# A change to a kernel

A Trainium2 kernel in raw Bass. Each change is traced through the code before it is run; then its result is given, and at the end why.

## The inputs

From the reference program:

~~~python
D_MODEL = 1024
BATCH = 1
SEQ = 1024
DEPTH = 1
DEC_BATCH = 8
DEC_SEQ = 1
PAST_LEN = 8192
PAGE_SIZE = 128
E_CONV = D_MODEL
E_POOL = D_MODEL
CONV_WIDTH = 31
CONV_BUF = CONV_WIDTH - 1
POOL_WINDOWS = (2, 4, 8, 16)
N_POOL_GROUPS = len(POOL_WINDOWS)
POOL_GROUP = E_POOL // N_POOL_GROUPS
POOL_BUF = max(POOL_WINDOWS) - 1
N_BRANCH = 2
D_IN = 3 * E_CONV + 2 * E_POOL + N_BRANCH * D_MODEL
RMS_EPS = 1e-6
LN_EPS = 1e-5
kernel_name = "conv_pool_gated_hybrid_step"
_drawn_inputs = setup_inputs
def setup_inputs(seed: int = 0) -> dict:
    key = jax.random.key(seed)
    ks = jax.random.split(key, 24)
    f32 = jnp.float32
    nrm = lambda k, s, sc: jax.random.normal(k, s, f32) * sc
    return {
        "x_prompt": nrm(ks[0], (BATCH, SEQ, D_MODEL), 1.0),
        "x_sample": nrm(ks[1], (DEC_BATCH, DEC_SEQ, D_MODEL), 1.0),
        "state_conv": nrm(ks[2], (DEPTH, DEC_BATCH, CONV_BUF, E_CONV), 1.0),
        "state_pool": nrm(ks[3], (DEPTH, DEC_BATCH, POOL_BUF, E_POOL), 1.0),
        "c_prompt": nrm(ks[4], (BATCH, D_MODEL), 1.0),
        "c_sample": nrm(ks[5], (DEC_BATCH, D_MODEL), 1.0),
        "w_ada": nrm(ks[6], (DEPTH, D_MODEL, 3 * D_MODEL), 0.5 * D_MODEL ** -0.5),
        "b_ada": nrm(ks[7], (DEPTH, 3 * D_MODEL), 0.01),
        "g_norm": 1.0 + nrm(ks[8], (DEPTH, D_MODEL), 0.02),
        "w_in": nrm(ks[9], (DEPTH, D_MODEL, D_IN), D_MODEL ** -0.5),
        "w_dw": nrm(ks[10], (DEPTH, CONV_WIDTH, E_CONV), CONV_WIDTH ** -0.5),
        "b_dw": nrm(ks[11], (DEPTH, E_CONV), 0.01),
        "ln_g": 1.0 + nrm(ks[12], (DEPTH, E_CONV), 0.02),
        "ln_b": nrm(ks[13], (DEPTH, E_CONV), 0.01),
        "w_a_out": nrm(ks[14], (DEPTH, E_CONV, D_MODEL), E_CONV ** -0.5),
        "w_grp": nrm(ks[15], (DEPTH, N_POOL_GROUPS, POOL_GROUP, POOL_GROUP), POOL_GROUP ** -0.5),
        "pool_scale": 1.0 + nrm(ks[16], (DEPTH, E_POOL), 0.1),
        "w_b_out": nrm(ks[17], (DEPTH, E_POOL, D_MODEL), E_POOL ** -0.5),
        "w_out": nrm(ks[18], (DEPTH, D_MODEL, D_MODEL), D_MODEL ** -0.5),
        "g_final": 1.0 + nrm(ks[19], (D_MODEL,), 0.02),
    }
def setup_inputs(seed=0):
    import zlib
    import numpy as np
    out = dict(_drawn_inputs(seed))
    spreads = {}
    factors = {'b_ada': 4.135,
     'g_norm': 2.839,
     'b_dw': 8.0,
     'ln_g': 8.0,
     'ln_b': 8.0,
     'pool_scale': 5.896,
     'g_final': 2.836}
    for name, (base, spread) in spreads.items():
        noise = np.random.default_rng([zlib.crc32(name.encode()), seed]).standard_normal(out[name].shape)
        drawn = base * np.exp(spread * noise) if base else spread * noise
        out[name] = __import__('jax').numpy.asarray(drawn.astype(out[name].dtype))
    for name, factor in factors.items():
        out[name] = (out[name] * factor).astype(out[name].dtype)
    return out
~~~

## The kernel

This version passes the check below. Parts that the changes do not touch are left out, as marked.

~~~python
from contextlib import ExitStack
import concourse.bass as bass
from concourse import mybir
F32 = mybir.dt.float32
F32R = mybir.dt.float32r
ACT = mybir.ActivationFunctionType
ALU = mybir.AluOpType
AX_X = mybir.AxisListType.X
P = 128
D = 1024
SEQ = 1024
NSAMP = 8
TOK = SEQ + NSAMP
CHUNKS = 3
CW = TOK // CHUNKS
KT = D // P
# ... lines 17 to 25 left out
QUAD = 32
QUADS = P // QUAD
QCOLS = TOK // QUADS
TOKBS = 4
TOKB = CW // TOKBS
# ... lines 31 to 41 left out
JOB_OUT = JOB_A + KT
# ... lines 43 to 54 left out
FIRST_PAIR_BLOCK = len(FIRST_JOBS)
# ... lines 56 to 83 left out
T_OF = {"P6": 0, "P7": 1, "P5": 2, "P4": 3}
# ... lines 85 to 178 left out
TAP0_AT = {GV_AT[form][g] + 2: (g, x) for g in range(PAIRS) for x, form in enumerate(("P3", "P4")) if (g, x) != (0, 0)}
# ... lines 180 to 187 left out
WARM_ADA = 2
WARM_TURN = 3
WARM_FIRST = 4
WARM_FINAL = 6
# ... lines 192 to 198 stand in the diff
N_POOLC = DOUBLINGS + 1 + 2 * POOL_MAX
def lo_count(s):
    return 2 + s + 1 if s < JOB_B else s + 1
def raw_count(s):
    return 16 * (s // 2 + 1) if s < JOB_B else 16 * (s // 2)
def build(nc, t):
    with ExitStack() as ctx:
# ... lines 206 to 214 left out
        hf = at("hf", [2 * KT, TOK], F32, zone_h)
        gr = at("gr", [2 * KT, TOK], F32R, zone_g)
        gf = at("gf", [2 * KT, TOK], F32, zone_g)
        bf = at("bf", [KT, TOK], F32, zone_b)
# ... lines 219 to 267 left out
        ones = one[:].broadcast_to([P, P])
# ... lines 269 to 278 left out
        sq_sum = stage_hi[:, 0, :]
        x_rstd = stage_hi[:, 0, 0:QCOLS]
        row_rstd = stage_hi[:, 1, :]
        full_a = stage_hi[:, 1, :]
        G_NORM, LN_G, LN_B, G_FINAL = range(4)
        ps8 = ctx.enter_context(nc.psum_tensor("ps8", [P, 8, 512], F32))
        ps = ps8[:, 0:6, :].rearrange("p (s c) t -> p s c t", s=2)
        aux = ps8[:, 6:8, :]
# ... lines 287 to 303 left out
        def out_t(form, part, full=False):
# ... lines 305 to 334 left out
        def cols(c):
            return slice(c * CW, (c + 1) * CW)
        def sem(name):
            return ctx.enter_context(nc.semaphore(name))
# ... lines 339 to 342 left out
        ada_loaded = [[sem(f"ada_loaded{i}_{half}") for half in range(2)] for i in range(4)]
# ... lines 344 to 361 left out
        out_stored = sem("out_stored")
# ... lines 363 to 435 left out
        x_new_ready = sem("x_new_ready")
        x_new_squared = sem("x_new_squared")
        x_new_summed = sem("x_new_summed")
        x_new_added = sem("x_new_added")
        f_var_done = sem("f_var_done")
        f_std_ready = sem("f_std_ready")
        f_inverse_ready = sem("f_inverse_ready")
# ... lines 443 to 448 stand in the diff
        def _(sp):
            for n in range(4):
                sp.dma_start(bf[:, 2 * n:2 * n + 2, :], t["x_t"][:, 2 * n:2 * n + 2, :]).then_inc(x_loaded[n], 16)
            for s in range(2):
                sp.dma_start(w_raw[:, s, 0:FORM_COLS], t["w_main"][s][:, 0:FORM_COLS]).then_inc(first_half_loaded[s], 16)
            for q in range(4):
                for half in range(2):
                    k = slice(half * KT // 2, (half + 1) * KT // 2)
# ... lines 457 to 502 left out
            lower, upper = slice(0, FORM_COLS), slice(FORM_COLS, 2 * FORM_COLS)
            for q in range(LAST):
# ... lines 505 to 510 left out
                m0 = FIRST_PAIR_BLOCK + 2 * n
# ... lines 512 to 514 left out
                elif form == "P1":
                    sp.dma_start(raw5[:, q % RAW_SLOTS, :], t["w_main"][m0][:, lower]).then_inc(raw_loaded[q % RAW_SLOTS], 16)
                elif form == "P2":
                    sp.dma_start(raw5[:, q % RAW_SLOTS, :], t["w_main"][m0][:, upper]).then_inc(raw_loaded[q % RAW_SLOTS], 16)
                elif form == "P4":
                    sp.dma_start(raw5[:, q % RAW_SLOTS, :], t["w_main"][m0 + 1][:, upper]).then_inc(raw_loaded[q % RAW_SLOTS], 16)
# ... lines 521 to 554 left out
            sp.dma_start(hf[:, KT:KT + 2, :], t["sig_b"][:, 0:2]).then_inc(sigb_loaded[0], 16)
# ... lines 556 to 560 left out
            for n in range(4):
                if n == 3:
                    sp.wait_ge(y_free, 16 * PAIRS)
                rows = slice(2 * n, 2 * n + 2)
                sp.dma_start(bf[:, rows, :], t["y_conv"][:, rows]).then_inc(y_loaded[n], 16)
            for n in range(1, 4):
                rows = slice(2 * n, 2 * n + 2)
                sp.dma_start(hf[:, KT + 2 * n:KT + 2 * n + 2, :], t["sig_b"][:, rows]).then_inc(sigb_loaded[n], 16)
# ... lines 569 to 571 left out
            sp.dma_start(hf[:, 0:KT, :], t["silu_z"]).then_inc(siluz_loaded, 16)
# ... lines 573 to 612 left out
            sp.wait_ge(x_new_ready, 1)
            load_x(2)
            sp.wait_ge(x_new_ready, 2)
# ... lines 616 to 618 left out
            sp.wait_ge(x_new_ready, 3)
            load_x(5)
            sp.wait_ge(x_new_ready, 4)
            load_x(4)
            sp.wait_ge(item_lo, OUT_SPLIT + 12)
            sp.dma_start(w_raw[:, 1, :], t["w_main"][MAIN_B + JOBS - 1 - JOB_B]).then_inc(raw_full[1], 16)
            sp.wait_ge(item_done, LAST + OUT_AT["P6", OUT_B] + 1)
            load_x(6)
# ... lines 627 to 636 stand in the diff
            first = FIRST_PAIR_BLOCK + 4 * c if c < N // 2 else MAIN_B + 2 * KT + OUT_TILE[OUT_A]
            tiles0, tiles1 = (t["w_main"][first + x:first + 4:2].rearrange("a p c -> p a c") for x in range(2))
            return tiles0[:, :, 0:FORM_COLS], tiles0[:, :, FORM_COLS:], tiles1[:, :, 0:FORM_COLS], tiles1[:, :, FORM_COLS:]
        def sum_output(c, n):
            return t["w_sums"][2 * c:2 * c + 2, n].rearrange("a p c -> p a c")
        @block.gpsimd
        def _(pool):
# ... lines 644 to 648 left out
            def add_row(r):
# ... lines 650 to 652 left out
                pool.dma_start(row_mean[:], t["y_conv"][:, r, :], accum_op=ALU.add).then_inc(mean_added, 16)
            def sum_phase(c, k):
# ... lines 655 to 661 left out
                if k == 1:
# ... lines 663 to 668 left out
                    pool.dma_start(s1, a22, accum_op=ALU.add).then_inc(added, 16)
                    pool.dma_start(s3, a11, accum_op=ALU.add).then_inc(added, 16)
# ... lines 671 to 673 left out
                if k == 3:
                    pool.wait_ge(copied, copies + 16)
                    pool.dma_start(s2, a11, accum_op=ALU.add).then_inc(added, 16)
# ... lines 677 to 679 left out
                if k == 5:
                    pool.wait_ge(copied, copies + 32)
                    pool.dma_start(s4, a12, accum_op=ALU.add).then_inc(added, 16)
            pool.wait_ge(ada_loaded[3][1], 16)
            for step in range(3 * SUM_CHUNKS + 3):
                c, k = step // 3, step % 3
                if c >= 1:
                    sum_phase(c - 1, 3 + k)
                if c < SUM_CHUNKS:
# ... lines 689 to 694 stand in the diff
                quad = slice(k % QUADS * QUAD, (k % QUADS + 1) * QUAD)
                return nc.tensor.matmul(bank[quad, :], c_act[:, k, :], w[:, k, :], start=(k < QUADS), stop=(k >= KT - QUADS),
                                        tile_position=(0, k % QUADS * QUAD))
            def modulation_turn(bank, rows):
# ... lines 699 to 707 stand in the diff
                if q == 2:
                    pe.wait_ge(x_std_ready, 1)
                if q == 3:
                    pe.wait_ge(ada_mod_done, 2)
                for half in range(2):
                    pe.wait_ge(ada_loaded[q][half], 16)
                    for k in range(half * KT // 2, (half + 1) * KT // 2):
                        last = modulation_product(ada_bank[q], k, ada_raw[:, q, :, :])
                    if (q, half) == (0, 0):
                        keep_warm(WARM_ADA)
                        spread_rstd()
                last.then_inc(ada_done, 1)
# ... lines 720 to 722 left out
            def square_sums(e):
                for g in range(QUADS):
                    quad = slice(g * QUAD, (g + 1) * QUAD)
                    last = nc.tensor.matmul(x_sums[quad, :], one[:].broadcast_to([P, QUAD]), hf[:, e, g * QCOLS:(g + 1) * QCOLS],
                                            start=(e == 0), stop=(e == KT - 1), tile_position=(0, g * QUAD))
                return last
            def spread_rstd():
                pe.wait_ge(x_inverse_ready, 1)
                for g in range(QUADS):
                    nc.tensor.matmul(rstd_bank[g], eye[:, g * QUAD:g * QUAD + 1].broadcast_to([P, P]), x_rstd,
                                     start=True, stop=True).then_inc(x_spread, 1)
            def token_sums(out, row, done):
                nc.tensor.matmul(out, ones, row, start=True, stop=True).then_inc(done, 1)
            pe.wait_ge(ones_ready, 1)
            keep_warm(WARM_SUMS)
            for e in range(KT):
                pe.wait_ge(x_squared, e + 1)
                last = square_sums(e)
                if e < KT - 1:
                    keep_warm(WARM_TILE)
            last.then_inc(x_var_done, 1)
            keep_warm(WARM_SPREAD)
            pe.wait_ge(small_loaded, 64)
            def k_step(s_par, k, w_cols, rhs_hi, rhs_lo, n_k, chunks=range(CHUNKS)):
                wh = w_hi[:, s_par, w_cols]
                wl = w_lo[:, s_par, w_cols]
                for c in chunks:
                    out = ps[:, s_par, c, 0:CW]
                    nc.tensor.matmul(out, wh, rhs_hi[:, cols(c)], start=(k == 0), stop=False)
                    nc.tensor.matmul(out, wh, rhs_lo[:, cols(c)], start=False, stop=False)
                for c in chunks:
                    last = nc.tensor.matmul(ps[:, s_par, c, 0:CW], wl, rhs_hi[:, cols(c)], start=False, stop=(k == n_k - 1))
                return last
            def h_step(i, k):
                return k_step(i % 2, k, slice(k * P, (k + 1) * P), hr[:, k, :], hr[:, KT + k, :], KT)
            def first_job(s):
                pe.wait_ge(w_lo_done, lo_count(s))
                pe.wait_ge(act_evac, s - 1)
                for k in range(KT):
                    last = h_step(s, k)
                last.then_inc(pe_done, 1)
# ... lines 764 to 791 left out
            for i in range(2):
                for k in range(together, KT):
                    if i == 0:
                        pe.wait_ge(h_lo_done, k + 1)
                    last = h_step(i, k)
                last.then_inc(pe_done, 1)
            for s in range(2, JOB_B):
                first_job(s)
            def block_product(q, bank, x_hi, x_lo, n_k=KH, start=False):
                wh, wl = ring(q)
                for k in range(n_k):
# ... lines 803 to 809 left out
                    for c in range(2):
                        t_cols = slice(c * QW, (c + 1) * QW)
                        last = nc.tensor.matmul(bank[:, c, :], wl[:, w_cols], x_hi[:, k, t_cols], start=False, stop=(k == n_k - 1),
                                                skip_group_check=True)
                return last
            def t_product(q, bank, form, start=False):
# ... lines 816 to 818 left out
                block_product(q, bank, tr[:, j, 0], tr[:, j, 1], start=start).then_inc(item_done, 1)
# ... lines 820 to 860 left out
            def job(s_par, hi, lo, after_k=None, before_k=None):
                for k in range(KT):
                    if before_k:
                        before_k(k)
                    last = k_step(s_par, k, slice(k * P, (k + 1) * P), hi[k], lo[k], KT)
                    if after_k:
                        after_k(k)
                last.then_inc(pe_done, 1)
# ... lines 869 to 902 left out
            for s in range(JOB_B, JOB_B + 2):
                for k in range(KH, KT):
                    pe.wait_ge(b_lo_done, k + 1)
                    last = b_step(s, k)
# ... lines 907 to 910 left out
                last.then_inc(pe_done, 1)
# ... lines 912 to 922 left out
            def gate_chunk(n):
                pe.wait_ge(gate_loaded, 16 * (n + 1))
                for k in range(KT):
                    last = modulation_product(aux[:, n, :], k, gate_raw)
                last.then_inc(gate_done, 1)
            def gate_turn(n):
                pe.wait_ge(gate_rows_ready, n + 1)
                modulation_turn(aux[:, n, :], gate_rows).then_inc(gate_turned, 1)
# ... lines 931 to 940 left out
            m_hi, m_lo = [gr[:, k, :] for k in range(KT)], [gr[:, KT + k, :] for k in range(KT)]
            single(JOB_OUT, m_hi, m_lo, before_k=lambda k: pe.wait_ge(m_lo_done, k + 1))
            single(JOB_OUT + 1, m_hi, m_lo)
            def out_t_product(i, bank, form, n, start=False):
                if n == OUT_A:
                    pe.wait_ge(t_lo_done, 4 + OUT_T_LO.index(form) + 1)
                block_product(OUT_SPLIT + i, bank, out_t(form, 0), out_t(form, 1), start=start).then_inc(item_done, 1)
            for i, (form, n) in enumerate(OUT_ITEMS):
# ... lines 949 to 966 left out
                    out_t_product(i, bank_a(n), form, n)
                if form == "P5":
                    pe.wait_ge(c12_out, n)
                    out_t_product(i, bank_c, form, n, start=True)
# ... lines 971 to 977 stand in the diff
            def spread(c):
                pe.wait_ge(eye_loaded, 16)
                pe.wait_ge(f_inverse_ready, c)
                for b in range(TOKBS):
                    column = tok_rstd[0:TOKB, c * TOKBS + b:c * TOKBS + b + 1]
                    last = nc.tensor.matmul(aux[:, c % 2, b * TOKB:(b + 1) * TOKB], column.broadcast_to([TOKB, P]),
                                            eye_end[0:TOKB, 0:TOKB], start=True, stop=True)
                last.then_inc(f_spread, 1)
            def last_product(c, s, after_k={}):
                for k in range(KT):
                    if c == 0 and s == JOBS - 1 and k == 0:
                        pe.wait_ge(w_lo_done, lo_count(FIRST_STRASSEN))
                        pe.wait_ge(c21_out, OUT_B + 1)
# ... lines 991 to 997 stand in the diff
            def sums_0():
                pe.wait_ge(c12_out, OUT_B + 1)
                pe.wait_ge(x_new_summed, 1)
                token_sums(aux[:, 0, 0:CW], sq_sum[:, cols(0)], f_var_done)
            def sums_1():
                pe.wait_ge(x_new_summed, 2)
                token_columns(1, [sq_sum])
            last_product(0, JOBS - 1)
            last_product(0, JOBS - 2)
            last_product(1, JOBS - 1, {SUMS_0_AT: sums_0})
            last_product(1, JOBS - 2)
# ... lines 1009 to 1015 stand in the diff
            token_columns(2, [sq_sum, bf[:, KT - 2, :]])
            spread(2)
        @block.scalar
        def _(act):
            def split_hi(slot, n, loaded):
                act.wait_ge(raw_full[slot], loaded)
                nc.scalar.activation(w_hi[:, slot, 0:n], w_raw[:, slot, 0:n], ACT.Copy).then_inc(w_hi_done, 1)
# ... lines 1023 to 1029 left out
            def ada_out(q):
# ... lines 1031 to 1033 left out
                nc.scalar.activation(ada_rows[:, q % 2, :], ada_bank[q], ACT.Copy).then_inc(ada_rows_ready, 1)
            def h_hi(e):
                q, j = e // 2, e % 2
                act.wait_ge(h_scaled, e + 1)
                nc.scalar.activation(hr[:, e, 0:SEQ], bf[:, e, 0:SEQ], ACT.Identity, bias=mod[:, q, j, 0:1]).then_inc(h_hi_done, 1)
                if j == 0:
                    act.wait_ge(h_samples_ready, q + 1)
                    nc.scalar.activation(hr[:, e:e + 2, SEQ:TOK], bf[:, e:e + 2, SEQ:TOK], ACT.Copy).then_inc(h_samples_hi, 1)
            def h_full(e):
                act.wait_ge(h_lo_done, e + 1)
                nc.scalar.activation(bf[:, e, 0:SEQ], bf[:, e, 0:SEQ], ACT.Identity, bias=mod[:, e // 2, e % 2, 0:1]).then_inc(h_full_done, 1)
            def first_split(s, half):
                n = slice(half * KT * P // 2, (half + 1) * KT * P // 2)
                act.wait_ge((raw_full if half else first_half_loaded)[s], 16)
                nc.scalar.activation(w_hi[:, s, n], w_raw[:, s, n], ACT.Copy).then_inc(w_hi_done, 1)
            for e in range(KT):
                act.wait_ge(x_loaded[e // 2], 16)
                nc.scalar.activation(hf[:, e, :], bf[:, e, :], ACT.Square).then_inc(x_squared, 1)
# ... lines 1052 to 1058 left out
            for g in range(2):
                act.wait_ge(x_spread, g + 1)
                nc.scalar.activation(row_rstd[:, g * QCOLS:(g + 1) * QCOLS], rstd_bank[g], ACT.Copy).then_inc(rstd_copied, 1)
# ... lines 1062 to 1087 left out
            def item_split(q):
# ... lines 1089 to 1102 left out
                nc.scalar.activation(ring(q)[0][:, 0:n], raw5[:, raw_slot(q), 0:n], ACT.Copy).then_inc(item_hi, 1)
# ... lines 1104 to 1107 left out
            for form in ("P6", "P7", "P5", "P4"):
                act.wait_ge(t_summed, 3 if form == "P6" else 4)
                nc.scalar.activation(tr[:, T_OF[form], 0], tf[:, T_OF[form], 1], ACT.Copy).then_inc(t_hi_done, 1)
# ... lines 1111 to 1138 left out
            def b_split_hi(e):
                if e < 6:
                    act.wait_ge(b_loaded[e], 16)
                    nc.scalar.activation(gr[:, B_HI[e], :], gf[:, B_LO[e], :], ACT.Copy).then_inc(b_hi_done, 1)
                else:
                    act.wait_ge(mix_out, 2 * PAIRS)
                    nc.scalar.activation(gr[:, B_HI[e], :], stage_lo[:, e - 6, :], ACT.Copy).then_inc(b_hi_done, 1)
            for slot in range(1, LAST + 1):
# ... lines 1147 to 1149 left out
                if form == "P1":
# ... lines 1151 to 1154 left out
                    nc.scalar.activation(bank_b, bank_a(n), ACT.Copy).then_inc(seeded, 1)
                if form == "P6":
                    if n:
                        act.wait_ge(c12_out, n)
                    nc.scalar.activation(halves(u2[:]), bank_a(n), ACT.Copy).then_inc(u2_ready, 1)
                if form == "P7":
                    if n:
                        act.wait_ge(c22_out, n)
                    nc.scalar.activation(halves(u3[:]), bank_a(n), ACT.Copy).then_inc(u3_ready, 1)
# ... lines 1164 to 1185 left out
                if slot in POOL_HI_AT:
                    g, x = POOL_HI_AT[slot]
                    act.wait_ge(p_ready, 2 * g + x + 1)
                    nc.scalar.activation(pool_p[:, x, :], sig[:, x, :], ACT.Copy).then_inc(p_hi_done, 1)
# ... lines 1190 to 1211 left out
            for c in range(CHUNKS):
                act.wait_ge(mean_done, c + 1)
                nc.scalar.activation(row_mean[:, cols(c)], aux[:, c % 2, 0:CW], ACT.Copy).then_inc(mean_ready, 1)
            for e in range(KT):
# ... lines 1216 to 1218 left out
                nc.scalar.activation(hf[:, e, :], bf[:, e, :], ACT.Square).then_inc(y_squared, 1)
            split_for(JOB_B + 2)
            for c in range(CHUNKS):
                act.wait_ge(y_var_done, c + 1)
                nc.scalar.activation(row_rstd[:, cols(c)], aux[:, c % 2, 0:CW], ACT.Sqrt, bias=eps[:, 1:2]).then_inc(y_std_ready, 1)
# ... lines 1224 to 1230 left out
            for e in range(KT):
                act.wait_ge(a_full, e + 1)
                nc.scalar.activation(br[:, e, :], full_a, ACT.Copy).then_inc(a_hi_done, 1)
# ... lines 1234 to 1238 left out
            for m in range(KT):
                if m in (3, 4):
                    n = m - 3
                    act.wait_ge(gate_done, n + 1)
                    nc.scalar.activation(gate_rows[:], aux[:, n, :], ACT.Copy).then_inc(gate_rows_ready, 1)
                split_for(JOB_A + m)
                act.wait_ge(m_full, m + 1)
                nc.scalar.activation(gr[:, m, :], hf[:, KT + m, :], ACT.Copy).then_inc(m_hi_done, 1)
            def final_square(n, m, t0, t1, square):
                row = hf[:, KT + m, t0:t1]
                act.wait_ge(x_new_ready, n + 1)
                nc.scalar.activation(square, row, ACT.Square).then_inc(x_new_squared, 1)
                act.wait_ge(x_new_squared, n + 1)
                nc.scalar.activation(row, row, ACT.Copy, scale=vecs[:, G_FINAL, m:m + 1]).then_inc(x_new_scaled, 1)
            def tile_square(n, m):
                if n >= 2:
                    act.wait_ge(x_new_added, n - 1)
                final_square(n, m, 0, TOK, sq_tile if n else sq_sum)
            def out_t_hi(form, count):
                act.wait_ge(t_summed, 4 + count)
                nc.scalar.activation(out_t(form, 0), out_t(form, 1, full=True), ACT.Copy).then_inc(t_hi_done, 1)
            def out_seed(n):
# ... lines 1261 to 1265 left out
                nc.scalar.activation(bank_b, bank_a(n), ACT.Copy).then_inc(seeded, 1)
            def last_hi(slot, n, items):
                act.wait_ge(item_done, LAST + items)
                act.wait_ge(raw_full[slot], raw_count(FIRST_STRASSEN + slot))
                nc.scalar.activation(w_hi[:, slot, n], w_raw[:, slot, n], ACT.Copy).then_inc(w_hi_done, 1)
# ... lines 1271 to 1281 left out
            for i, (form, n) in enumerate(OUT_ITEMS):
                act.wait_ge(item_done, LAST + i + 1)
                if form == "P6":
                    if n == OUT_B:
                        act.wait_ge(c12_out, n)
                    nc.scalar.activation(halves(u2_out), bank_a(n), ACT.Copy).then_inc(u2_ready, 1)
                if form == "P7":
                    if n == OUT_B:
                        act.wait_ge(c22_out, n)
                    nc.scalar.activation(halves(u3_out), bank_a(n), ACT.Copy).then_inc(u3_ready, 1)
# ... lines 1292 to 1299 left out
                if (form, n) == ("P5", OUT_B):
                    last_hi(1, slice(0, KT * P), 12)
                if (form, n) == ("P4", OUT_B):
                    last_hi(0, slice(0, FORM_COLS), 13)
                if (form, n) == ("P3", OUT_B):
                    last_hi(0, slice(FORM_COLS, KT * P), 14)
            tile_square(4, 5)
            tile_square(5, 4)
# ... lines 1308 to 1314 stand in the diff
                    nc.scalar.activation(row_rstd[:, cols(c)], aux[:, 0, 0:CW], ACT.Sqrt, bias=eps[:, 0:1]).then_inc(f_std_ready, 1)
# ... lines 1316 to 1321 stand in the diff
            links = [0]
            def link(ins):
                links[0] += 1
                ins.then_inc(dve_chain, 1)
                dve.wait_ge(dve_chain, links[0])
# ... lines 1327 to 1329 left out
            def wide(ap, n):
                return ap.unsqueeze(2).broadcast_to([P, ap.shape[1], n])
            def modulation(q):
                dve.wait_ge(ada_turned, q + 1)
                link(v.tensor_tensor(mod[:, q, :, :], ada_bank[q][:, 0:ADA_BLOCKS * NMOD].rearrange("p (j n) -> p j n", j=ADA_BLOCKS),
                                     wide(ada_b[:, q, :], NMOD), ALU.add))
                link(v.scalar_tensor_tensor(out=mod[:, q, 2:4, :], in0=mod[:, q, 2:4, :], scalar=1.0,
                                                in1=wide(vecs[:, G_NORM, 2 * q:2 * q + 2], NMOD), op0=ALU.add, op1=ALU.mult))
                dve.sem_inc(ada_mod_done, 1)
            def first_split(s, half):
                n = slice(half * KT * P // 2, (half + 1) * KT * P // 2)
# ... lines 1341 to 1346 left out
            for g in range(2, QUADS):
                dve.wait_ge(x_spread, g + 1)
                link(v.tensor_copy(row_rstd[:, g * QCOLS:(g + 1) * QCOLS], rstd_bank[g]))
            dve.wait_ge(small_loaded, 64)
            def h_samples(q):
                xs = bf[:, 2 * q:2 * q + 2, SEQ:TOK]
                link(v.tensor_tensor(xs, xs, mod[:, q, 2:4, 1:NMOD], ALU.mult))
                link(v.tensor_tensor(xs, xs, row_rstd[:, SEQ:TOK].unsqueeze(1).broadcast_to([P, 2, NSAMP]), ALU.mult))
                v.tensor_tensor(xs, xs, mod[:, q, 0:2, 1:NMOD], ALU.add).then_inc(h_samples_ready, 1)
            def h_tile(e):
                q, j = e // 2, e % 2
                xp = bf[:, e, 0:SEQ]
                v.scalar_tensor_tensor(out=xp, in0=xp, scalar=mod[:, q, 2 + j, 0:1], in1=row_rstd[:, 0:SEQ], op0=ALU.mult, op1=ALU.mult).then_inc(h_scaled, 1)
            def h_lo(e):
                q, j = e // 2, e % 2
                if j == 0:
                    dve.wait_ge(h_samples_hi, q + 1)
                    v.tensor_tensor(hr[:, KT + e:KT + e + 2, SEQ:TOK], bf[:, e:e + 2, SEQ:TOK], hr[:, e:e + 2, SEQ:TOK].bitcast(F32), ALU.subtract)
                dve.wait_ge(h_hi_done, e + 1)
                v.scalar_tensor_tensor(out=hr[:, KT + e, 0:SEQ], in0=bf[:, e, 0:SEQ], scalar=mod[:, q, j, 0:1], in1=hr[:, e, 0:SEQ].bitcast(F32),
                                       op0=ALU.add, op1=ALU.subtract).then_inc(h_lo_done, 1)
# ... lines 1368 to 1379 left out
            t1, t2, t3, t4 = (tf[:, T_OF[form], 1] for form in ("P5", "P6", "P7", "P4"))
            dve.wait_ge(ada_done, 4)
            dve.wait_ge(h_full_done, KH)
            link(v.tensor_tensor(t1, bf[:, 0:KH, HALVES[0]], bf[:, 0:KH, HALVES[1]], ALU.subtract))
            dve.sem_inc(t_summed, 1)
            dve.wait_ge(h_full_done, KT)
            v.tensor_tensor(t3, bf[:, KH:KT, HALVES[1]], bf[:, 0:KH, HALVES[1]], ALU.subtract).then_inc(t_summed, 1)
# ... lines 1387 to 1407 left out
            def first_value(x):
# ... lines 1409 to 1411 left out
                v.tensor_tensor(by_chunk(conv_u[:, x, CONV_BUF:CONV_BUF + TOK]), ps_job(s), by_chunk(stage_hi[:, x, :]), ALU.mult).then_inc(glu_evac, 1)
# ... lines 1413 to 1430 left out
            def results(slot):
# ... lines 1432 to 1434 left out
                if form == ("P5" if n else "P7"):
# ... lines 1436 to 1439 left out
                    v.scalar_tensor_tensor(out=halves(row), in0=bank_c, scalar=-1.0, in1=halves(u3[:]), op0=ALU.mult, op1=ALU.subtract).then_inc(c22_out, 1)
# ... lines 1441 to 1447 left out
                if form == "P3":
# ... lines 1449 to 1452 left out
                    v.tensor_tensor(halves(row), bank_c, halves(u2[:]), ALU.add).then_inc(c12_out, 1)
# ... lines 1454 to 1460 left out
                if form == "P2" and kind == "glu_value":
# ... lines 1462 to 1464 left out
                    v.tensor_tensor(halves(row_of(n, 0)[:, first]), bank_b, halves(sig[:, 0, first]), ALU.mult).then_inc(c11_out, 1)
                if form == "P4" and kind == "glu_value":
                    dve.wait_ge(item_done, slot)
                    dve.wait_ge(act_out, ACT_OUT["C21", n - 1])
                    v.scalar_tensor_tensor(out=halves(row_of(n, 1)[:, first]), in0=bank_a(n), scalar=-1.0, in1=halves(sig[:, 1, first]),
                                           op0=ALU.mult, op1=ALU.mult).then_inc(c21_out, 1)
# ... lines 1471 to 1516 left out
            def tap(g, x):
# ... lines 1518 to 1526 left out
                ins = v.scalar_tensor_tensor(out=y, in0=conv_u[:, x, k:k + SEQ], scalar=par_all[:, g, x, k:k + 1], in1=y,
                                             op0=ALU.mult, op1=ALU.add)
                ins.then_inc(dve_chain, 1)
# ... lines 1530 to 1581 left out
            def merge_b(m):
# ... lines 1583 to 1586 left out
                v.tensor_tensor(by_chunk(row), ps_job(s), by_chunk(row), ALU.mult).then_inc(dve_evac, 1)
# ... lines 1588 to 1590 left out
            for e in range(KT):
                dve.wait_ge(y_loaded[e // 2], 16)
                v.tensor_tensor(bf[:, e, :], bf[:, e, :], row_mean[:], ALU.subtract).then_inc(y_centred, 1)
# ... lines 1594 to 1596 left out
            for e in range(1, KT):
                dve.wait_ge(y_squared, e + 1)
                v.tensor_tensor(sq_sum, hf[:, 0, :] if e == 1 else sq_sum, hf[:, e, :], ALU.add).then_inc(y_sq_summed, 1)
# ... lines 1600 to 1605 left out
            for e in range(KT):
# ... lines 1607 to 1609 left out
                last = v.tensor_tensor(bf[:, e, :], bf[:, e, :], row_rstd, ALU.mult)
                last.then_inc(y_normed, 1)
            dve.wait_ge(siluz_loaded, 16)
            dve.wait_ge(y_normed, KT)
            for e in range(KT):
                dve.wait_ge(y_silu, e + 1)
                v.tensor_tensor(full_a, bf[:, e, :], hf[:, e, :], ALU.mult).then_inc(a_full, 1)
# ... lines 1617 to 1624 left out
            for m in range(KT):
# ... lines 1626 to 1629 left out
                v.tensor_tensor(by_chunk(t_row), ps_job(s), by_chunk(t_row), ALU.mult).then_inc(dve_evac, 1)
                dve.wait_ge(dve_evac, s + 1 - JOB_B)
                v.tensor_tensor(m_row, t_row, m_row, ALU.add).then_inc(m_full, 1)
# ... lines 1633 to 1635 left out
                if m in (4, 5):
                    n = m - 4
                    dve.wait_ge(gate_turned, n + 1)
                    v.tensor_tensor(mod[:, 4 + n, :, :], aux[:, n, 0:ADA_BLOCKS * NMOD].rearrange("p (j n) -> p j n", j=ADA_BLOCKS),
                                    wide(ada_b[:, 4 + n, :], NMOD), ALU.add).then_inc(gate_ready, 1)
            def new_x(m, c0, c1):
                gate = mod[:, 4 + m // 4, m % 4, :]
                for c in range(c0, c1):
                    w = min(CW, SEQ - c * CW)
                    last = v.scalar_tensor_tensor(out=hf[:, KT + m, c * CW:c * CW + w], in0=ps[:, (JOB_OUT + m) % 2, c, 0:w],
                                                  scalar=gate[:, 0:1], in1=x_res(m)[:, c * CW:c * CW + w], op0=ALU.mult, op1=ALU.add)
                if c1 == CHUNKS:
                    xs = hf[:, KT + m, SEQ:TOK]
                    link(v.tensor_tensor(xs, ps[:, (JOB_OUT + m) % 2, CHUNKS - 1, CW - NSAMP:CW], gate[:, 1:NMOD], ALU.mult))
                    last = v.tensor_tensor(xs, xs, x_res(m)[:, SEQ:TOK], ALU.add)
                return last
# ... lines 1652 to 1654 left out
            def plain_x(m):
# ... lines 1656 to 1659 left out
                dve.sem_inc(x_new_ready, 1)
# ... lines 1661 to 1670 left out
            def out_result(i):
# ... lines 1672 to 1678 left out
                if form == "P2":
                    dve.wait_ge(xres_loaded[0], landed)
                    v.scalar_tensor_tensor(out=halves(hf[:, KT + m, first]), in0=bank_b, scalar=mod[:, 4 + m // 4, m % 4, 0:1],
                                           in1=halves(x_res(m)[:, first]), op0=ALU.mult, op1=ALU.add).then_inc(c11_out, 1)
                if form == "P5":
                    dve.wait_ge(u3_ready, n + 1)
                    v.scalar_tensor_tensor(out=halves(hf[:, KT + m + 1, second]), in0=bank_c, scalar=-1.0, in1=halves(u3_out),
                                           op0=ALU.mult, op1=ALU.subtract).then_inc(c22_out, 1)
# ... lines 1687 to 1689 left out
                if form == "P4":
                    link(v.scalar_tensor_tensor(out=halves(hf[:, KT + m + 1, first]), in0=bank_a(n),
                                                scalar=minus_gate[:, (m + 1) // 4, (m + 1) % 4:(m + 1) % 4 + 1],
                                                in1=halves(x_res(m + 1)[:, first]), op0=ALU.mult, op1=ALU.add))
                    dve.sem_inc(c21_out, 1)
                    dve.sem_inc(x_new_ready, 1)
                if form == "P3":
                    dve.wait_ge(u2_ready, n + 1)
                    v.tensor_tensor(halves(hf[:, KT + m, second]), bank_c, halves(u2_out), ALU.add).then_inc(c12_out, 1)
                    dve.wait_ge(c12_out, n + 1)
                    second_half(m)
                    dve.sem_inc(x_new_ready, 1)
# ... lines 1702 to 1705 left out
            m_rows = hf[:, KT:2 * KT, :]
# ... lines 1707 to 1711 left out
            v.tensor_scalar(minus_gate[:], mod[:, 4:6, :, 0], -1.0, None, ALU.mult)
# ... lines 1713 to 1715 left out
            link(v.scalar_tensor_tensor(out=ot2, in0=ot1, scalar=-1.0, in1=m_rows[:, KH:KT, HALVES[1]], op0=ALU.mult, op1=ALU.subtract))
            dve.sem_inc(t_summed, 1)
            link(v.scalar_tensor_tensor(out=ot4, in0=ot2, scalar=-1.0, in1=m_rows[:, KH:KT, HALVES[0]], op0=ALU.mult, op1=ALU.subtract))
# ... lines 1719 to 1726 left out
            for i in range(len(OUT_ITEMS)):
# ... lines 1728 to 1736 left out
                if OUT_ITEMS[i] == ("P5", OUT_B):
                    last_lo(1, slice(0, KT * P), lo_count(FIRST_STRASSEN))
                if OUT_ITEMS[i] == ("P4", OUT_B):
                    last_lo(0, slice(0, FORM_COLS), lo_count(FIRST_STRASSEN + 1))
                if OUT_ITEMS[i] == ("P3", OUT_B):
                    last_lo(0, slice(FORM_COLS, KT * P), lo_count(FIRST_STRASSEN + 2))
            add_square(4)
            add_square(5)
            def last_x(c, j):
                n = 2 * c + j
# ... lines 1747 to 1757 stand in the diff
            def inverse(c):
                dve.wait_ge(f_std_ready, c + 1)
                column = tok_rstd[0:TOKB, c * TOKBS:(c + 1) * TOKBS]
                v.reciprocal(column, column).then_inc(f_inverse_ready, 1)
            parts = iter(OUT_PARTS)
# ... lines 1763 to 1769 stand in the diff
            last_x(0, 1)
            last_sum(0, last_two)
            dve.wait_ge(f_std_ready, 1)
            link(v.reciprocal(row_rstd[:, cols(0)], row_rstd[:, cols(0)]))
            last_x(1, 0)
            norm(row_rstd[:, cols(0)])
            last_x(1, 1)
            last_sum(1, last_two)
            norm(row_rstd[:, cols(0)])
            last_x(2, 0)
            inverse(1)
            last_sum(2, [0])
            dve.wait_ge(f_spread, 1)
            norm(aux[:, 1, 0:CW])
            last_x(2, 1)
# ... lines 1785 to 1791 stand in the diff
    import concourse.bacc as bacc
    from concourse.bass_utils import run_bass_kernel_spmd
    a = {k: np.asarray(v) for k, v in inputs.items()}
    cat = np.concatenate
# ... lines 1796 to 1800 left out
    w_in = {kind: column_blocks(a["w_in"][0][:, part * D:(part + 1) * D]) for kind, part in W_IN_PART.items()}
# ... lines 1802 to 1809 left out
    order = [np.arange(part * D + 2 * q * P, part * D + (2 * q + 2) * P) for q in range(PAIRS) for part in (0, 1)]
# ... lines 1811 to 1848 left out
    def rows(x):
# ... lines 1850 to 1852 left out
    y = rows(r["y"])
    samples = {k: r[k].transpose(3, 2, 1, 0).reshape(1, NSAMP, -1, D) for k in ("conv_s", "pool_s")}
    return (y[None, :SEQ], y[SEQ:, None], rows(r["conv_p"])[None, None], samples["conv_s"],
            rows(r["pool_p"])[None, None], samples["pool_s"])
~~~

## The check

Each version is built for the chip and then run in the instruction-level simulator with its race detector on. The run must end, and the outputs must be finite and agree with the reference within bounds. A version can fail by a data race, a semaphore race, a deadlock, NaN or inf, wrong values, a read of memory that it has not written, or a refusal by the build. The simulator fills memory that was never written with NaN and refuses most reads of bytes that still belong to an earlier tile.

## Change 1, to the kernel above

~~~diff
--- before.py
+++ after.py
@@ -192,7 +192,9 @@
 SUMS_0_AT = 5
 SUMS_1_AT = 6
 SPREAD_AT = 3
-OUT_PARTS = [(0, 0, 4), (0, 4, KT), (1, 0, 4), (1, 4, KT), (2, 0, 2), (2, 2, 4), (2, 4, 6), (2, 6, KT)]
+OUT_PARTS = [(0, 0, 4), (0, 4, KT), (1, 0, 4), (1, 4, KT), (2, 0, 2), (2, 2, 4), (2, 4, 6)]
+POOL_PART = (2, 6, KT)
+LAST_ORDER = [0, 2, 1]
 B_HI = [0, 1, 2, 3, 8, 9, 10, 11]
 B_LO = [4, 5, 6, 7, 12, 13, 14, 15]
 N_PAR = CONV_W + 2
@@ -443,6 +445,8 @@
         f_spread = sem("f_spread")
         x_new_scaled = sem("x_new_scaled")
         y_out_ready = sem("y_out_ready")
+        y_pool_ready = sem("y_pool_ready")
+        f_copied = sem("f_copied")
         dve_chain = sem("dve_chain")
         block = ctx.enter_context(nc.Block())
         @block.sync
@@ -627,10 +631,16 @@
             load_x(7)
             sp.wait_ge(item_lo, OUT_SPLIT + 14)
             sp.dma_start(w_raw[:, 0, :], t["w_main"][MAIN_B + JOBS - 2 - JOB_B]).then_inc(raw_full[0], 16)
-            for n, (c, m0, m1) in enumerate(OUT_PARTS):
+            def store_y_part(c, m0, m1):
+                columns = cols(LAST_ORDER[c])
+                sp.dma_start(t["y"][:, m0:m1, columns], hf[:, KT + m0:KT + m1, columns]).then_inc(out_stored, 16)
+            for n, part in enumerate(OUT_PARTS):
+                if n == len(OUT_PARTS) - 1:
+                    sp.wait_ge(y_pool_ready, 1)
+                    store_y_part(*POOL_PART)
                 sp.wait_ge(y_out_ready, n + 1)
-                sp.dma_start(t["y"][:, m0:m1, cols(c)], hf[:, KT + m0:KT + m1, cols(c)]).then_inc(out_stored, 16)
-            sp.wait_ge(out_stored, 16 * len(OUT_PARTS))
+                store_y_part(*part)
+            sp.wait_ge(out_stored, 16 * (len(OUT_PARTS) + 1))
             sp.wait_ge(conv_state_stored, 32 * PAIRS)
             sp.wait_ge(pool_state_stored, 32 * PAIRS)
         def sum_inputs(c):
@@ -689,6 +699,12 @@
                     sum_phase(c, k)
                 if step in MEAN_AT:
                     add_row(MEAN_AT[step])
+            c, m0, m1 = POOL_PART
+            columns = cols(LAST_ORDER[c])
+            pool.wait_ge(x_new_scaled, KT + 2 * c)
+            pool.wait_ge(f_copied, 1)
+            rows = hf[:, KT + m0:KT + m1, columns]
+            nc.gpsimd.tensor_tensor(rows, rows, row_rstd[:, columns].unsqueeze(1).broadcast_to([P, m1 - m0, CW]), ALU.mult).then_inc(y_pool_ready, 1)
         @block.tensor
         def _(pe):
             def modulation_product(bank, k, w):
@@ -699,9 +715,9 @@
                 for j in range(ADA_BLOCKS):
                     last = nc.tensor.matmul(bank[:, j * NMOD:(j + 1) * NMOD], rows[:, j * P:(j + 1) * P], pick[:], start=True, stop=True)
                 return last
-            def keep_warm(n):
+            def keep_warm(n, bank=1):
                 for _ in range(n):
-                    nc.tensor.matmul(ps[:, 1, 1, 0:P], ones, ones, start=True, stop=True)
+                    nc.tensor.matmul(ps[:, 1, bank, 0:P], ones, ones, start=True, stop=True)
             def ada(q):
                 if q == 0:
                     pe.wait_ge(c_ready, 1)
@@ -971,7 +987,7 @@
             def token_columns(c, rows):
                 for b in range(TOKBS):
                     for n, row in enumerate(rows):
-                        t0 = c * CW + b * TOKB
+                        t0 = LAST_ORDER[c] * CW + b * TOKB
                         last = nc.tensor.matmul(aux[0:TOKB, c % 2, b:b + 1], row[:, t0:t0 + TOKB], one[:],
                                                 start=(n == 0), stop=(n == len(rows) - 1))
                 last.then_inc(f_var_done, 1)
@@ -991,7 +1007,7 @@
                         pe.wait_ge(c11_out, OUT_B + 1)
                     if c == 0 and s == JOBS - 2 and k in (0, KH):
                         pe.wait_ge(w_lo_done, lo_count(FIRST_STRASSEN + 1 + k // KH))
-                    last = k_step(s % 2, k, slice(k * P, (k + 1) * P), m_hi[k], m_lo[k], KT, chunks=[c])
+                    last = k_step(s % 2, k, slice(k * P, (k + 1) * P), m_hi[k], m_lo[k], KT, chunks=[LAST_ORDER[c]])
                     if k in after_k:
                         after_k[k]()
                 last.then_inc(pe_done, 1)
@@ -1009,7 +1025,7 @@
             last_product(2, JOBS - 1, {SUMS_1_AT: sums_1})
             last_product(2, JOBS - 2, {SPREAD_AT: lambda: spread(1)})
             pe.wait_ge(x_new_ready, KT)
-            keep_warm(WARM_FINAL)
+            keep_warm(WARM_FINAL, 0)
             pe.wait_ge(f_std_ready, 1)
             pe.wait_ge(x_new_summed, 3)
             pe.wait_ge(x_new_squared, KT - 2 + 2 * CHUNKS)
@@ -1308,7 +1324,7 @@
             for c in range(CHUNKS):
                 for j in range(2):
                     m = KT - 1 - j
-                    t0, t1 = c * CW, (c + 1) * CW
+                    t0, t1 = LAST_ORDER[c] * CW, (LAST_ORDER[c] + 1) * CW
                     final_square(KT - 2 + 2 * c + j, m, t0, t1, bf[:, m, t0:t1])
                 act.wait_ge(f_var_done, c + 1)
                 if c == 0:
@@ -1316,6 +1332,8 @@
                 else:
                     nc.scalar.activation(tok_rstd[0:TOKB, c * TOKBS:(c + 1) * TOKBS], aux[0:TOKB, c % 2, 0:TOKBS], ACT.Sqrt,
                                          bias=eps[0:TOKB, 0:1]).then_inc(f_std_ready, 1)
+            act.wait_ge(f_spread, 2)
+            nc.scalar.activation(row_rstd[:, cols(LAST_ORDER[2])], aux[:, 0, 0:CW], ACT.Copy).then_inc(f_copied, 1)
         @block.vector
         def _(dve):
             v = nc.vector
@@ -1747,11 +1765,12 @@
                 m = KT - 1 - j
                 dve.wait_ge(pe_done, FIRST_STRASSEN + n + 1)
                 dve.wait_ge(xlast_loaded[m % 2], 16)
-                new_x(m, c, c + 1).then_inc(x_new_ready, 1)
+                new_x(m, LAST_ORDER[c], LAST_ORDER[c] + 1).then_inc(x_new_ready, 1)
             def last_sum(c, tiles):
                 for j in tiles:
                     dve.wait_ge(x_new_squared, KT - 2 + 2 * c + j + 1)
-                    ins = v.tensor_tensor(sq_sum[:, cols(c)], sq_sum[:, cols(c)], bf[:, KT - 1 - j, cols(c)], ALU.add)
+                    columns = cols(LAST_ORDER[c])
+                    ins = v.tensor_tensor(sq_sum[:, columns], sq_sum[:, columns], bf[:, KT - 1 - j, columns], ALU.add)
                     if j != tiles[-1]:
                         link(ins)
                 ins.then_inc(x_new_summed, 1)
@@ -1763,7 +1782,7 @@
             def norm(rstd):
                 c, m0, m1 = next(parts)
                 dve.wait_ge(x_new_scaled, KT + 2 * c)
-                rows = hf[:, KT + m0:KT + m1, cols(c)]
+                rows = hf[:, KT + m0:KT + m1, cols(LAST_ORDER[c])]
                 v.tensor_tensor(rows, rows, rstd.unsqueeze(1).broadcast_to([P, m1 - m0, CW]), ALU.mult).then_inc(y_out_ready, 1)
             last_two = [0, 1]
             last_x(0, 0)
@@ -1785,7 +1804,7 @@
             norm(aux[:, 1, 0:CW])
             inverse(2)
             dve.wait_ge(f_spread, 2)
-            for _ in range(4):
+            for _ in range(3):
                 norm(aux[:, 0, 0:CW])
 def kernel(**inputs):
     import numpy as np
~~~

### Trace

1. Hunks in order.
   - Constants: `OUT_PARTS` falls to 7 entries; `POOL_PART = (2, 6, KT)` and `LAST_ORDER = [0, 2, 1]` are new.
   - Semaphores `y_pool_ready` and `f_copied` are added.
   - SP: stores go through `store_y_part`, the pool part is stored before the last `y_out_ready` wait, and the expression for the `out_stored` total changes.
   - GpSimd: one `tensor_tensor` on `hf` tiles 6 and 7, with `row_rstd` as second input.
   - PE: `keep_warm` takes a bank; `token_columns` and `last_product` take permuted columns; the final warm-up uses bank 0.
   - ACT: permuted columns in the last squares; a new copy `aux[:, 0, 0:CW]` to `row_rstd`.
   - DVE: permuted columns in `last_x`, `last_sum` and `norm`; the last loop makes 3 trips.

2. Chunk geometry. TOK = 1032, CW = 344, TOKB = 86. Position 0 is columns 0:344, position 1 is 688:1032, position 2 is 344:688. In `token_columns(1, …)`, t0 = 688 + 86b, so b = 3 ends at 1032. For c = 2 the range is 344 to 688. Both stay inside the row.

3. Does `new_x` still cover the samples? Position 1 calls `new_x(m, 2, 3)`: w = min(344, 336) = 336, and `c1 == CHUNKS` runs the linked sample pair. Position 2 calls `new_x(m, 1, 2)`: w = min(344, 680) = 344, and `last` is the loop's instruction. `link` counts in trace order, so moving a link earlier keeps its waits consistent.

4. Product banks. `last_product(1, …)` now writes `ps[:, s%2, 2]` and position 2 writes `ps[:, s%2, 1]`. `last_x` reads `ps[:, (JOB_OUT + m) % 2, LAST_ORDER[c]]` after `pe_done` reaches `FIRST_STRASSEN + 2c + j + 1`, and products are issued in that c, j order. The printed `c21_out` wait sits at c = 0, and PE issues position 1 after it. The condition over the `c11_out` wait is left out; its neighbours test `c == 0`. No printed wait frees bank 1 later than bank 2.

5. Would the final warm-up destroy a result? The last product lies in bank (1, 1) or (0, 1) and may be unread. `keep_warm(WARM_FINAL, 0)` writes `ps[:, 1, 0, 0:P]`, which held position 0. `pe.wait_ge(x_new_ready, KT)` means eight increments: six tiles, then `last_x(0, 0)` and `last_x(0, 1)`. Bank 0 has been read by then, so moving the warm-up there is what keeps chunk 1 whole.

6. Sums. `last_sum(1, …)` adds squares at 688:1032, and ACT writes those at the same t0 and t1. `sums_1` waits for `x_new_summed` 2 and sums those columns into `aux[0:86, 1, 0:4]`. Position 2: `last_sum(2, [0])` adds tile 7, and PE adds `bf[:, KT - 2, :]` itself after `x_new_squared` 12 and `x_new_summed` 3. ACT's square counts run 7, 8, then 9, 10, then 11, 12. Values agree with their columns.

7. Counts. The `norm` calls are two with `row_rstd`, two with `aux[:, 1]`, three with `aux[:, 0]`: seven, against seven `OUT_PARTS`. SP at n = 6 waits for `y_pool_ready` 1, stores tiles 6 and 7, then waits for `y_out_ready` 7. Eight stores give 128, and the final wait is 16 × (7 + 1) = 128. Columns stored follow `LAST_ORDER`, and tiles 0 to 7 of position 2 are covered once.

8. Is the GpSimd operation legal and ordered? All its operands are in SBUF: `hf[:, 14:16, 344:688]` in place and `row_rstd[:, 344:688]` broadcast. It waits for `x_new_scaled` 8 + 4 = 12, which ACT raises after the last scaling, and for `f_copied`, raised by the copy that fills its second input. DVE's remaining parts stop at tile 6, so no `hf` bytes are shared. Declarations of `stage_hi` are left out; `row_rstd` already serves float32 operands.

9. Can the new waits form a cycle? ACT waits for `f_spread` 2; PE raises it after `f_inverse_ready` 2; DVE raises that in `inverse(2)` after `f_std_ready` 3; ACT raised that in its last trip, before the new wait. GpSimd then waits on ACT, and SP on GpSimd. Nothing earlier waits on `f_copied` or `y_pool_ready`. The chain ends.

10. Does the copy into `row_rstd[:, cols(1)]` meet another user of those bytes? The final normalisations with `row_rstd` read only columns 0:344. Old uses as `full_a` and the y row lie before the output phase on ACT and DVE, and the chain of step 9 passes through DVE. What else aliases the staging rows is left out.

11. What does the copy read? ACT: `act.wait_ge(f_spread, 2)`, then `nc.scalar.activation(row_rstd[...], aux[:, 0, 0:CW], ACT.Copy)`. DVE: `dve.wait_ge(f_spread, 2)`, then three times `norm(aux[:, 0, 0:CW])`. `aux` is `ps8[:, 6:8, :]`, so both engines read bank 6 over all 128 partitions, all four quadrants.

12. Is there any order between these two readers? Both are released by the same value 2 of `f_spread`. DVE's first norm also waits for `x_new_scaled` 12, which ACT raised earlier. ACT raises `f_copied` after the copy, and only GpSimd waits for it. DVE raises `y_out_ready`, and only SP waits for it. No semaphore runs either way.

13. Do the two overlap in time? DVE's first norm streams 2 × 344 = 688 float32 elements per partition and is followed by two more; ACT's copy streams 344. Both start when the spread lands, so overlap is expected. The Trainium skill's page "PSUM — Partial Sum Buffer" states that ScalarE reading against VectorE reading on one bank and quadrant raises `PSUM_COLLISION`, even on the same bytes, and that the hardware does not arbitrate.

14. Was this pair present before? In the old ending only DVE read `aux[:, 0, 0:CW]` after `f_spread` 2. ACT's last read of that bank was the Sqrt for c = 2, ahead of `spread(2)` through `f_std_ready` and `f_inverse_ready`. While DVE used `aux[:, 1]`, ACT's Sqrt used `aux[:, 0]`, another bank. The unordered pair is new.

15. Weighing. Indices, counts, columns, bank reuse and the GpSimd operand chain hold in the printed lines. The one fault is the unordered pair of reads of bank 6 by ACT and DVE, a PSUM bank conflict met on practically every schedule. The doubt is whether the detector counts two reads of a bank as a conflict; if it does not, the outputs should be right and the version would pass. The forecast is a bank conflict between the new ACT copy and the first `norm(aux[:, 0, 0:CW])`.

Verdict before the run: it fails with a data race (chance of passing: 42 in 100).

### Result

The version failed with a data race.

~~~text
PsumBankConflict: PSUM bank conflict (core 0): DVE READ(ps8) and the earlier Activation READ(ps8) both use PSUM bank 6, partitions 0-31, and nothing orders them: the earlier instruction is Activation instruction #593 and engine DVE is only synchronized with Activation instructions through #592.
Prior Instruction I-10093 : ACT Activation wait:S[f_spread]>=2 out=[dt.float32@stage_hi_72_set+1376:[[2064, 128], [1, 344]]] in=[dt.float32@ps8_set+3072:[[4096, 128], [1, 344]], 0, 1, 0] func=ActivationFunctionType.Copy  update:S[f_copied]++1
Current Instruction I-12119 : DVE TensorTensor wait:S[x_new_scaled]>=12 out=[dt.float32@hf_50_set+8600:[[16512, 128], [1032, 2], [1, 344]]] in=[dt.float32@hf_50_set+8600:[[16512, 128], [1032, 2], [1, 344]], dt.float32@ps8_set+3072:[[4096, 128], [0, 2], [1, 344]]] op=AluOpType.mult  update:S[y_out_ready]++1
~~~

## Trying a fix

Steps 11 and 12 found it: prior I-10093 is ACT's copy from `ps8` offset 3072 = 6 × 512, bank 6; current I-12119 is DVE's first last-loop norm, unordered after Activation #593. DVE must wait for `f_copied`, which orders all three norms without delaying the copy GpSimd needs.

~~~diff
--- before.py
+++ after.py
@@ -1805,4 +1805,5 @@
             inverse(2)
             dve.wait_ge(f_spread, 2)
+            dve.wait_ge(f_copied, 1)
             for _ in range(3):
                 norm(aux[:, 0, 0:CW])
~~~

ACT raises `f_copied` on completion of its only copy, so all three norms read bank 6 afterwards. No cycle arises: ACT needs `f_spread` 2, which rests on `inverse(2)`, ahead of the new wait on DVE. No count changes, and `f_copied` is raised once for two waiters. The remaining risk is a fault the first stop hid, such as an alias of `row_rstd` or an early product bank in left-out lines; the printed order makes that unlikely. Chance of passing: 88 in 100.

The patched version passed the check.

The run confirms that DVE's wait for `f_copied` cures the fault; the patched version was not run on a chip. "ACT raises `f_copied` on completion of its only copy" is false as worded: ACT makes many copies, and this one alone raises `f_copied`. The patch gives up the overlap of DVE's first last-loop norm with ACT's copy. GpSimd keeps its part, and its multiply may still overlap DVE's norms. "DVE must wait for `f_copied`" is too strong: a wait by ACT for `y_out_ready` 7 before the copy would order the pair too (not run), but it would hold GpSimd's part back until the norms are done.

## Why change 1 failed

The rule, from the checker's message and the Trainium skill's page "PSUM — Partial Sum Buffer", is that two engines may not use one PSUM bank and quadrant unordered, two reads included. Before the change, DVE was the only reader after the spread, and ACT's earlier Sqrt was ordered ahead of it. The page measures ScalarE-read with VectorE-read as raising an error, with mostly wrong data for colliding readers, so on a chip the run would end with that error, and its outputs could be wrong, if the reads overlap (not run).

The trace in hindsight. The forecast was right, although its odds left much room for a pass. Steps 11 and 12 decided it, and step 14 correctly found the pair new. The result settles step 15's doubt "whether the detector counts two reads of a bank as a conflict": it does.

Recounted and holding: 7 norms, 8 stores giving 128, `x_new_scaled` 12, t0 from 688 to a last end at 1032. Step 4 is false where it says that the condition over the `c11_out` wait is left out: that wait is line 991, shown in the diff, directly below the printed `c21_out` wait and at the same depth, so `if c == 0 and s == JOBS - 1 and k == 0:` governs both. Steps 8 and 10 rested partly on left-out lines (the declarations of the staging rows and their aliases). The permuted order, the bank-0 warm-up and the GpSimd operand chain all remain in the patched version, which passed with them together; no run tested any of them alone.

To carry over. When a change adds an access to a PSUM bank and quadrant that another engine also uses, check that semaphores order the two accesses, directly or through other engines; a shared wait on the producer does not, and two unordered reads by different engines conflict as a read and a write do.
